# A change to a kernel

A Trainium2 kernel in raw Bass. Each change is traced through the code before it is run; then its result is given, and at the end why.

## The inputs

From the reference program:

~~~python
D_MODEL = 1024
BATCH = 1
SEQ = 256
DEPTH = 2
HEAD_DIM = 64
N_HEADS = D_MODEL // HEAD_DIM
N_MIXERS = 4
GROUP_HEADS = N_HEADS // N_MIXERS
GROUP_WIDTH = GROUP_HEADS * HEAD_DIM
D_FF = 4 * D_MODEL
NORM_EPS = 1e-6
Q_BLOCK = 128
NEG_INF = -1e30
FORCE = 1e30
TINY = 1e-30
N_BUCKETS = 32
MAX_DISTANCE = 128
N_BIAS_HEADS = 3 * GROUP_HEADS
MOBA_BLOCK = 256
MOBA_TOPK = 3
MOBA_Q_CHUNK = 64
NSA_KV_DIM = HEAD_DIM
CMP_LEN = 32
CMP_STRIDE = 16
CMP_HIDDEN = 256
SLC_LEN = 64
SLC_TOPN = 4
WINDOW = 512
DIFF_HALF = HEAD_DIM // 2
SPLIT_SIZES = ((GROUP_WIDTH,) * 3
               + (GROUP_WIDTH,) * 3
               + (GROUP_WIDTH,)
               + (NSA_KV_DIM,) * 6
               + (3 * GROUP_HEADS,)
               + (GROUP_WIDTH,) * 3)
D_IN = sum(SPLIT_SIZES)
GRID_W = 64
CTX_LEN = 256
N_MIXERS_2 = 3
CHUNK = 64
EPS = 1e-6
ALPHA = (2 * DEPTH) ** 0.25
BETA = (8 * DEPTH) ** -0.25
M_INNER = 2 * D_MODEL
M_HEADS = 4
M_DV = M_INNER // M_HEADS
M_DQK = M_DV // 2
def setup_inputs(seed=0):
    out = dict(first_inputs(seed))
    for name, value in second_inputs(seed + 1).items():
        if name != "x":
            out[name + "_2"] = value
    return out
def setup_inputs(seed=0):
    import zlib
    import numpy as np
    out = dict(_drawn_inputs(seed))
    spreads = {}
    factors = {'cmp_pos_k': 8.0,
     'cmp_pos_v': 3.117,
     'diff_lambda': 3.555,
     'ada_b_2': 5.054,
     'ffn_conv_b_2': 8.0,
     'm_conv_b_2': 8.0,
     'm_w_gates_2': 3.162,
     'm_norm_g_2': 8.0,
     'a_w_dq_2': 8.0,
     'a_q_norm_2': 8.0,
     'a_w_uq_2': 8.0,
     'a_w_dkv_2': 3.552,
     'a_kv_norm_2': 8.0,
     'a_w_out_2': 3.721}
    for name, (base, spread) in spreads.items():
        noise = np.random.default_rng([zlib.crc32(name.encode()), seed]).standard_normal(out[name].shape)
        drawn = base * np.exp(spread * noise) if base else spread * noise
        out[name] = jnp.asarray(drawn.astype(out[name].dtype))
    for name, factor in factors.items():
        out[name] = (out[name] * factor).astype(out[name].dtype)
    return out
~~~

## The kernel

This version passes the check below. Parts that the changes do not touch are left out, as marked.

~~~python
import math
from contextlib import ExitStack
import numpy as np
import concourse.bass as bass
from concourse import mybir
P = 128
F32 = mybir.dt.float32
ALU = mybir.AluOpType
ACT = mybir.ActivationFunctionType
AX = mybir.AxisListType.X
D = 1024
KD = D // P
T = 256
T2 = 2 * T
LAT = T
DEPTH = 2
EPS = 1e-6
NEG = -1e30
HD = 64
CMP_N = 15
SLOT = 2048
R = 2
BANKS = 8
SIDE = 4
CMP_W = 4
ADA_W = 24
SIDE_W = CMP_W + ADA_W
ALPHA = (2 * DEPTH) ** 0.25
NFF = 22
MIXER = 61 * 512 + 256
MH = 4
MK = 16
AH = 8
A_SCALE = 192 ** -0.5
OFF = (0, 512, 1024, 1280)
T_AT = (0, 0, T, T)
class Plan:
    def __init__(self):
        self.at, self.n = {}, 0
    def add(self, name, count=1):
        self.at[name] = self.n
        self.n += count
    def __call__(self, name, i=0):
        return self.at[name] + i
# ... lines 45 to 61 left out
UNITS = units()
NU = len(UNITS)
FR = mybir.dt.float32r
# ... lines 65 to 97 left out
def consts_layout():
    p = Plan()
    p.add("ident", 128)
    p.add("ones", 128)
    p.add("rope", 256)
    p.add("tri", 256)
    p.add("pick", 127)
    return p
PAR = params_layout()
PAR1 = params1_layout()
CON = consts_layout()
class Group:
    def __init__(self, name, tickets, K, T_, src, natural=False, fresh=None):
        self.fresh = fresh
        self.name, self.tickets, self.K, self.T, self.src, self.natural = name, tickets, K, T_, src, natural
        across = tickets // (T_ // P) * 4 if natural else tickets
        self.kc = next(c for c in (8, 4, 2) if c * across <= SLOT // P)
        self.slots = -(-K // self.kc)
class Stream:
    def __init__(self):
        self.w, self.g, self.split, self.q = {}, {}, [], 0
        self.n, self.chunks, self.raised = 0, [], 0
        self.cell, self.held = 0, [None] * 4
    def direct(self, name, count=1):
        self.w[name] = self.n
        self.n += count
# ... lines 124 to 126 left out
        g.w0, g.s0, g.q0 = self.n, len(self.split), self.q
# ... lines 128 to 253 left out
ST = stream_plan()
N = ticket_plan()
def W(name, i=0):
    return ST.w[name] + i
def G(*name):
    return ST.g[name if len(name) > 1 else name[0]]
class Count:
    def __init__(self):
        self.n = {}
    def __call__(self, sem, more=1):
        self.n[id(sem)] = self.n.get(id(sem), 0) + more
        return self.n[id(sem)]
def build(nc, tokens, stream, side, params, params1, consts, onehot, out, scratch):
    with ExitStack() as ctx:
        def sb(name, shape):
            return ctx.enter_context(nc.sbuf_tensor(name, shape, F32))
        def sem(name):
            return ctx.enter_context(nc.semaphore(name))
        bank = [ctx.enter_context(nc.psum_tensor(f"bank{i}", [P, 512], F32)) for i in range(BANKS)]
        ring = sb("ring", [P, R, SLOT])
        ws = ctx.enter_context(nc.sbuf_tensor("ws", [P, 2, 2, SLOT], FR))
        xs = ctx.enter_context(nc.sbuf_tensor("xs", [P, 2, 4 * T], FR))
        slot_full = [sem(f"slot_full{i}") for i in range(R)]
        side_full = [sem(f"side_full{i}") for i in range(SIDE)]
        w_high = sem("weights_high_ready")
        slot_done = sem("slot_done")
# ... lines 280 to 282 left out
        bank_full = [sem(f"bank_full{i}") for i in range(BANKS)]
        bank_free = [sem(f"bank_free{i}") for i in range(BANKS)]
# ... lines 285 to 290 left out
        stat = sb("stat", [P, 2, T2])
        A1 = MIXER
        arena = sb("arena", [P, A1])
        def region(off, shape):
            n = int(np.prod(shape))
            ap = arena[:, off:off + n]
            if len(shape) == 2:
                ap = ap.rearrange("p (a b) -> p a b", a=shape[0])
            if len(shape) == 3:
                ap = ap.rearrange("p (a b c) -> p a b c", a=shape[0], b=shape[1])
            return ap
        def par_at(name, i=0, n=1):
            return par[:, PAR(name, i):PAR(name, i) + n]
        def con_at(name, n):
            return con[:, CON(name):CON(name) + n]
        ident = con_at("ident", 128)
        ones = con_at("ones", 128)
# ... lines 308 to 340 left out
        def par1_at(name, i=0, n=1):
            return par1[:, PAR1(name, i):PAR1(name, i) + n]
# ... lines 343 to 352 left out
        hs = xm
        xc = region(o("xc"), (MK, T2))
        mv = region(o("v"), (4, MH * T2))
        mqk = region(o("qk"), (4, T2))
# ... lines 357 to 362 left out
        ctmp = region(o("xm"), (4, T2))
        graw = region(o("xm") + 4 * T2, (4, T2))
        fup = region(o("xm") + 8 * T2, (4, T2))
# ... lines 366 to 397 left out
        hs_ready = sem("mixer_output_ready")
        ln_ready = sem("layer_norm_ready")
        ffa_ready = sem("feed_forward_inner_ready")
        centre_ready = sem("centre_tap_ready")
# ... lines 402 to 412 left out
        rstd_ready = sem("rstd_ready")
# ... lines 414 to 429 left out
        def ps(n, lo=0, hi=512):
            return bank[n % BANKS][:, lo:hi]
        def side_at(j):
            return (j + 1) % SIDE
        SRC = {"mixed": mixed, "act": act, "xm": xm, "xc": xc, "hs": hs, "ckv": ckv, "cq": cq, "aoT": aoT}
        def source(g, k):
            if g.src in ("h", "ffa"):
                return (hT if g.src == "h" else ffa)[:, k, T2 - g.T:]
            return SRC[g.src][:, k, :]
        def split_x(q, i):
            return xs[:, i, ST.chunks[q][3] * T:ST.chunks[q][3] * T + ST.chunks[q][0].T]
        def chunk_end(q):
            g, k, raised = ST.chunks[q][:3]
            if k < g.K - 1:
                return chunk_done, raised
            n = N(g.name) + g.tickets - 1
            return bank_full[n % BANKS], n // BANKS + 1
        def follows(s_):
            return s_ + 1 < len(ST.split) and ST.split[s_ + 1][0] == ST.split[s_][0] + 1
        block = ctx.enter_context(nc.Block())
        @block.sync
        def _(sp):
# ... lines 452 to 456 left out
            for i in range(R):
                sp.dma_start(ring[:, i, :], stream[i]).then_inc(slot_full[i], 16)
            sp.wait_ge(bank_free[N("bias") % BANKS], N("bias") // BANKS + 1)
            sp.dma_start(scratch, relu[0:12, 0, :]).then_inc(dma_bv, 16)
# ... lines 461 to 466 left out
            def load(w):
                sp.wait_ge(slot_done, w - R + 1)
                sp.dma_start(ring[:, w % R, :], stream[w]).then_inc(slot_full[w % R], 16)
            def load_span(first, end):
                with sp.Fori(0, (end - first) // R) as turn:
                    for i in range(R):
                        sp.wait_ge(slot_done, turn * R + (first + i - R + 1))
                        sp.dma_start(ring[:, (first + i) % R, :], stream[turn * R + (first + i)]
                                     ).then_inc(slot_full[(first + i) % R], 16)
                for w in range(end - (end - first) % R, end):
                    load(w)
            def load_side(l, j):
                n = N(("rms1", l)) if j < SIDE else N(("hid", l), j - SIDE) if j < SIDE + CMP_W else N(("ada", l, j - SIDE - CMP_W))
                sp.wait_ge(bank_full[n % BANKS], n // BANKS + 1)
                sp.dma_start(side_slots[:, side_at(j), :], side[SIDE_W * l + j]).then_inc(side_full[side_at(j)], 16)
# ... lines 482 to 499 left out
        def _(pe):
            seen = Count()
            mm = nc.tensor.matmul
            def slot(w, kc):
                n = SLOT // kc
                return ring[:, w % R, 0:kc * n].rearrange("p (k n) -> p k n", k=kc)
            def side_weights(l, j, kc):
                pe.wait_ge(side_full[side_at(j)], 16 * (SIDE_W // SIDE * l + j // SIDE + 1))
                return side_slots[:, side_at(j), :].rearrange("p (k n) -> p k n", k=kc)
            def linear(g):
                N0 = N(g.name)
                for k in range(g.K):
                    w, j, q = g.w0 + k // g.kc, k % g.kc, g.q0 + k
                    if j == 0:
                        pe.wait_ge(slot_done, w + 1)
                    pe.wait_ge(x_done, q + 1)
                    cols = SLOT // g.kc
                    a = [ws[:, (g.s0 + k // g.kc) % 2, i, j * cols:(j + 1) * cols] for i in range(2)]
                    x = [split_x(q, i) for i in range(2)]
                    for p in range(g.tickets):
                        n = N0 + p
                        if k == 0:
                            if n >= BANKS:
                                pe.wait_ge(bank_free[n % BANKS], n // BANKS)
                        for i, (wi, xi) in enumerate(((0, 0), (0, 1), (1, 0))):
                            first, last = k == i == 0, k == g.K - 1 and i == 2
                            if not g.natural:
                                ins = mm(ps(n, 0, g.T), a[wi][:, p * P:(p + 1) * P], x[xi], start=first, stop=last)
                            else:
                                nh = g.tickets // (g.T // P)
                                width = 396 if nh == 2 and g.T == T and p % 2 else 512
                                ins = mm(ps(n, 0, width), x[xi][:, (p // nh) * P:(p // nh + 1) * P],
                                         a[wi][:, (p % nh) * 512:(p % nh) * 512 + width], start=first, stop=last)
                        if k == g.K - 1:
                            ins.then_inc(bank_full[n % BANKS], 1)
                        elif p == g.tickets - 1:
                            ins.then_inc(chunk_done, 1)
            def sum_squares(n, src, chunks, cols, stationary, by_chunk=False):
                if not by_chunk:
                    pe.wait_ge(sq_ready, seen(sq_ready))
                if n >= BANKS:
                    pe.wait_ge(bank_free[n % BANKS], n // BANKS)
                for k in range(chunks):
                    if by_chunk:
                        pe.wait_ge(sq_ready, seen(sq_ready))
                    ins = mm(ps(n, 0, cols), stationary, src(k), start=(k == 0), stop=(k == chunks - 1))
                ins.then_inc(bank_full[n % BANKS], 1)
# ... lines 547 to 693 left out
            for h in range(MH):
# ... lines 695 to 697 left out
                        pe.wait_ge(bank_free[n % BANKS], n // BANKS)
                    r = 32 * z + h
                    mm(ps(n), ident[0:64, r:r + 1].to_broadcast([64, P]), rows[0:64, 0, :], start=True, stop=True).then_inc(bank_full[n % BANKS], 1)
                linear(G("m_qk", h))
                for n in range(N(("m_qk", h)), N(("m_qk", h)) + 4):
                    pe.wait_ge(bank_free[n % BANKS], n // BANKS + 1)
                for st_ in range(4):
# ... lines 705 to 708 left out
                        ins = mm(ps(n, 0, T2 - T_AT[st_]), mqk[:, 2 + c, st_ * P:(st_ + 1) * P], mqk[:, c, T_AT[st_]:],
                                 start=(c == 0), stop=(c == 1))
                    ins.then_inc(bank_full[n % BANKS], 1)
                linear(G("m_og", h))
                pe.wait_ge(bank_free[N(("m_QK", h), 3) % BANKS], N(("m_QK", h), 3) // BANKS + 1)
                n = N(("m_den", h))
                if n >= BANKS:
# ... lines 716 to 719 left out
                        ins = mm(bank[n % BANKS][0:64, T_AT[st_]:T2], con[:, CON("pick") + 63 - r:CON("pick") + 127 - r],
                                 mP[:, z, OFF[st_]:OFF[st_] + T2 - T_AT[st_]], start=(z + st_ == 0), stop=(z == 1 and st_ == 3))
                ins.then_inc(bank_full[n % BANKS], 1)
                pe.wait_ge(rden_ready, seen(rden_ready))
                for z in range(2):
                    n = N(("m_rec", h), z)
                    if n >= BANKS:
                        pe.wait_ge(bank_free[n % BANKS], n // BANKS)
                    r = 32 * z + h
                    mm(ps(n), ident[0:64, r:r + 1].to_broadcast([64, P]), rows[0:64, 2, :], start=True, stop=True).then_inc(bank_full[n % BANKS], 1)
                pe.wait_ge(W_ready, seen(W_ready))
                for e in range(4):
                    n = N(("m_PV", h), e)
                    if n >= BANKS:
                        pe.wait_ge(bank_free[n % BANKS], n // BANKS)
                    for st_ in range(4):
                        ins = mm(ps(n, T_AT[st_], T2), mv[:, st_, h * T2 + e * P:h * T2 + (e + 1) * P],
                                 mP[:, 0, OFF[st_]:OFF[st_] + T2 - T_AT[st_]], start=(st_ == 0), stop=(st_ == 3))
                    ins.then_inc(bank_full[n % BANKS], 1)
                sum_squares(N(("m_rms", h)), lambda k: mqk[:, k, :], 4, T2, ones)
            linear(G("m_out"))
            def layer_norm(i, lo, name):
                n = N(("mean", i))
                if n >= BANKS:
                    pe.wait_ge(bank_free[n % BANKS], n // BANKS)
                for k in range(KD):
                    pe.wait_ge(bank_free[N(name, k) % BANKS], N(name, k) // BANKS + 1)
                    ins = mm(ps(n, 0, T2 - lo), ones, xT[:, k, lo:], start=(k == 0), stop=(k == KD - 1))
                ins.then_inc(bank_full[n % BANKS], 1)
                sum_squares(N(("var", i)), lambda k: sq2[:, k, lo:], KD, T2 - lo, ones, True)
            def ffn(l):
                for i in range((NFF // 2, 6)[l]):
                    linear(G("ffn_in", l, i))
                linear(G("ffn_out", l))
# ... lines 754 to 809 left out
        def _(act_):
# ... lines 811 to 816 left out
            def weights_to(s_):
                while fed["w"] <= s_:
                    i = fed["w"]
                    w = ST.split[i][0]
                    act_.wait_ge(slot_full[w % R], 16 * (w // R + 1))
                    if i >= 2:
                        act_.wait_ge(*chunk_end(ST.split[i - 2][1]))
                    do(ws[:, i % 2, 0, :], ring[:, w % R, :], ACT.Copy).then_inc(w_high, 1)
                    fed["w"] += 1
            def feed_to(q_):
                while fed["q"] <= q_:
                    q = fed["q"]
                    g, k, _, _, before = ST.chunks[q]
                    s_ = g.s0 + k // g.kc
                    weights_to(s_)
                    if g.src == "ffa":
                        act_.wait_ge(ffa_ready, NFF * g.name[1] + k + 1)
                    elif g.fresh is not None:
                        act_.wait_ge(h_ready, KD * g.fresh + k + 1)
                    if before is not None:
                        act_.wait_ge(*chunk_end(before))
                    do(split_x(q, 0), source(g, k), ACT.Copy).then_inc(x_high, 1)
                    fed["q"] += 1
                    if (k % g.kc == 1 or k == g.K - 1) and follows(s_):
                        weights_to(s_ + 1)
            def feed(g, more=0):
                feed_to(g.q0 + g.K - 1 + more)
            def squares(dst, src):
                do(dst, src, ACT.Square).then_inc(sq_ready, 1)
            def norm_squares(name):
                for k in range(KD):
                    if name:
                        act_.wait_ge(bank_free[N(name, k) % BANKS], N(name, k) // BANKS + 1)
                    squares(act[:, k, :], xT[:, k, LAT:])
            def rstd(n, cols, count):
                act_.wait_ge(bank_full[n % BANKS], n // BANKS + 1)
                do(stat[:, 1, 0:cols], ps(n, 0, cols), ACT.Ln, bias=eps[:, :], scale=1.0 / count).then_inc(bank_free[n % BANKS], 1)
                act_.wait_ge(bank_free[n % BANKS], n // BANKS + 1)
                do(stat[:, 0, 0:cols], stat[:, 1, 0:cols], ACT.Exp, scale=-0.5).then_inc(rstd_ready, 1)
            act_.wait_ge(bank_full[N("bias") % BANKS], N("bias") // BANKS + 1)
            do(relu[0:12, 0, :], bank[N("bias") % BANKS][0:12, :], ACT.Copy).then_inc(bank_free[N("bias") % BANKS], 1)
# ... lines 858 to 860 left out
            act_.wait_ge(bank_free[N("xT", KD - 1) % BANKS], N("xT", KD - 1) // BANKS + 1)
            do(cs[:, :], par_at("cond", 0, 16), ACT.Silu).then_inc(cs_ready, 1)
            for l in range(DEPTH):
                norm_squares(("down", l - 1) if l else None)
# ... lines 865 to 901 left out
                for i in range(NU + 3):
# ... lines 903 to 934 left out
                    if 0 <= i - 3 < NU and UNITS[i - 3]["last"]:
                        u, n = UNITS[i - 3], N(("O", l, i - 3))
                        act_.wait_ge(bank_full[n % BANKS], n // BANKS + 1)
                        half = slice(u["row"], u["row"] + 64)
                        do(mixed[half, u["chunk"], :], bank[n % BANKS][half, 0:T], ACT.Copy).then_inc(bank_free[n % BANKS], 1)
                act_.wait_ge(bank_free[N(("O", l, NU - 1)) % BANKS], N(("O", l, NU - 1)) // BANKS + 1)
                squares(relu[:, 0, :].rearrange("p (a b) -> p a b", a=2), mixed[:, 6:8, :])
# ... lines 942 to 959 left out
            def scale_residual(fresh, lo):
                act_.wait_ge(h_ready, KD * (fresh + 1))
                do(xT[:, :, lo:], xT[:, :, lo:], ACT.Copy, scale=ALPHA).then_inc(scaled_ready, 1)
            def centre_tap(dst, n, cols, w, b):
                return do(dst, ps(n, 0, cols), ACT.Identity, scale=w[:, 1:2], bias=b)
            for i in range(5):
                if i < 4:
                    nxt = G("m_up", i)
                for k in range(KD):
                    if i < 4:
                        feed_to(nxt.q0 + k)
                    if i and 2 <= k < 6:
                        j = 4 * (i - 1) + k - 2
                        act_.wait_ge(conv_ready, seen(conv_ready))
                        do(xc[:, j, :], mqk[:, j % 4, :], ACT.Silu).then_inc(silu_ready, 1)
                if i < 3:
                    feed_to(nxt.q0 + KD + 1)
# ... lines 977 to 996 left out
            act_.wait_ge(bank_full[n % BANKS], n // BANKS + 1)
            do(aT.rearrange("p a b -> p (a b)"), ps(n, 0, 256), ACT.Copy).then_inc(bank_free[n % BANKS], 1)
            for h in range(MH):
                feed(G("m_v", h), 1)
                for t in range(4):
                    n = N(("m_v", h), t)
                    act_.wait_ge(bank_full[n % BANKS], n // BANKS + 1)
                    do(mv[:, t, h * T2:(h + 1) * T2], ps(n), ACT.Copy).then_inc(bank_free[n % BANKS], 1)
                    if t == 1:
                        feed(G("m_v", h), 2)
            for h in range(MH):
                g = G("m_qk", h)
                for z, spans in enumerate((((0, 512), (640, 1280), (1408, 1536)), ((0, 128), (256, 1152), (1280, 1536)))):
                    feed_to(g.q0 + 5 + 5 * z)
                    act_.wait_ge(D_ready, seen(D_ready))
                    for lo, hi in spans:
# ... lines 1013 to 1015 left out
                for j in range(4):
                    n = N(("m_qk", h), j)
                    act_.wait_ge(bank_full[n % BANKS], n // BANKS + 1)
                    (do(mqk[:, j, :], ps(n), ACT.Copy, scale=1.0 if j < 2 else 1.0 / 16)).then_inc(bank_free[n % BANKS], 1)
                feed(G("m_og", h), int(h < 3))
                for j in range(4):
# ... lines 1022 to 1024 left out
                act_.wait_ge(bank_free[N(("m_PV", h), 3) % BANKS], N(("m_PV", h), 3) // BANKS + 1)
                do(mqk.rearrange("p a b -> p (a b)"), hs[:, 4 * h:4 * h + 4, :].rearrange("p a b -> p (a b)"), ACT.Square
                   ).then_inc(sq_ready, 1)
                rstd(N(("m_rms", h)), T2, T2)
            act_.wait_ge(hs_ready, MH)
            feed(G("m_out"))
            def layer_norm(i, lo):
                for k in range(KD):
                    act_.wait_ge(centred_ready, KD * i + k + 1)
                    squares(sq2[:, k, lo:], xT[:, k, lo:])
                rstd(N(("var", i)), T2 - lo, D)
            def ffn(l, lo):
                groups, per = ((NFF // 2, 2), (6, 4))[l]
                for i in range(groups + 1):
                    last = i == groups
                    nxt = G("ffn_out", l) if last else G("ffn_in", l, i)
                    before = G("ffn_in", l, i - 1).tickets // 2 if i else 0
                    for k in range(KD):
                        feed_to(nxt.q0 + k)
                        if 2 <= k < 2 + before:
                            j = per * (i - 1) + k - 2
                            c = ctmp[:, j % 4, lo:]
                            act_.wait_ge(conv_ready, seen(conv_ready))
                            do(c, c, ACT.Silu).then_inc(act_silu, 1)
                    if last:
                        feed(nxt)
                        continue
                    feed_to(nxt.q0 + KD + 1)
                    if i == 0:
                        scale_residual((5, 7)[l], lo)
                    for p in range(nxt.tickets // 2):
                        j = per * i + p
                        n = N(nxt.name) + 2 * p
                        act_.wait_ge(bank_full[n % BANKS], n // BANKS + 1)
                        if j >= 4:
                            act_.wait_ge(ffa_ready, NFF * l + j - 3)
                        centre_tap(ctmp[:, j % 4, lo:], n, T2 - lo, par_at(("fconv_w", l), 3 * j, 3), par_at(("fconv_b", l), j)
                                   ).then_inc(centre_ready, 1)
                        do(graw[:, j % 4, lo:], ps(n, 0, T2 - lo), ACT.Copy).then_inc(bank_free[n % BANKS], 1)
                        n += 1
                        act_.wait_ge(bank_full[n % BANKS], n // BANKS + 1)
                        do(fup[:, j % 4, lo:], ps(n, 0, T2 - lo), ACT.Copy).then_inc(bank_free[n % BANKS], 1)
            layer_norm(0, 0)
            ffn(0, 0)
            layer_norm(1, 0)
# ... lines 1070 to 1134 left out
        def _(dve):
# ... lines 1136 to 1140 left out
            def weights_to(s_):
                while fed["w"] <= s_:
                    i = fed["w"]
                    w = ST.split[i][0]
                    dve.wait_ge(w_high, i + 1)
                    v.tensor_tensor(ws[:, i % 2, 1, :], ring[:, w % R, :], ws[:, i % 2, 0, :].bitcast(F32), ALU.subtract
                                    ).then_inc(slot_done, 1)
                    fed["w"] += 1
            def feed_to(q_):
                while fed["q"] <= q_:
                    q = fed["q"]
                    g, k, _, _, before = ST.chunks[q]
                    s_ = g.s0 + k // g.kc
                    weights_to(s_)
                    if g.src == "ffa":
                        dve.wait_ge(ffa_ready, NFF * g.name[1] + k + 1)
                    elif g.fresh is not None:
                        dve.wait_ge(h_ready, KD * g.fresh + k + 1)
                    dve.wait_ge(x_high, q + 1)
                    v.tensor_tensor(split_x(q, 1), source(g, k), split_x(q, 0).bitcast(F32),
                                    ALU.subtract).then_inc(x_done, 1)
                    fed["q"] += 1
                    if (k % g.kc == 1 or k == g.K - 1) and follows(s_):
                        weights_to(s_ + 1)
            def feed(g, more=0):
                feed_to(g.q0 + g.K - 1 + more)
            def normed(gain, g):
                dve.wait_ge(rstd_ready, seen(rstd_ready))
                for k in range(KD + 2):
                    if k < KD:
                        stt(hT[:, k, LAT:], xT[:, k, LAT:], par_at(gain, k), stat[:, 0, 0:T], ALU.mult, ALU.mult
                            ).then_inc(h_ready, 1)
                    if k >= 2:
                        feed_to(g.q0 + k - 2)
# ... lines 1175 to 1180 left out
            for l in range(DEPTH):
# ... lines 1182 to 1188 left out
                dve.wait_ge(lam_exp, seen(lam_exp))
                v.tensor_tensor(lam[:, 4:5], lam[:, 3:4], lam[:, 2:3], ALU.subtract).then_inc(dve_own, 1)
                dve.wait_ge(dve_own, own(dve_own))
                v.tensor_scalar(lam[:, 5:6], lam[:, 4:5], -lam_init, None, ALU.add).then_inc(dve_own, 1)
                dve.wait_ge(dve_own, own(dve_own))
                v.tensor_scalar(lam[:, 6:7], par_at(("subln", l)), 1.0 - lam_init, None, ALU.mult).then_inc(dve_own, 1)
                dve.wait_ge(dve_own, own(dve_own))
                for i in range(3):
# ... lines 1197 to 1302 left out
                def residual(name):
                    for g in range(KD):
                        n = N((name, l), g)
                        dve.wait_ge(bank_full[n % BANKS], n // BANKS + 1)
                        v.tensor_tensor(xT[:, g, LAT:], xT[:, g, LAT:], ps(n, 0, T), ALU.add).then_inc(bank_free[n % BANKS], 1)
# ... lines 1308 to 1324 left out
            def mod_at(l, part, k, seg):
                c = 2 * (KD * part + k) + 1 - seg
                return mod[:, l, c:c + 1]
            def modulate(l, part, k, segs=(0, 1)):
                for seg in segs:
                    t = slice(seg * T, seg * T + T)
                    ins = v.tensor_scalar(hT[:, k, t], xT[:, k, t], mod_at(l, part + 1, k, seg), mod_at(l, part, k, seg),
                                          ALU.mult, ALU.add)
                ins.then_inc(h_ready, 1)
            def outer_taps(dst, src, w, segs):
                d3, s3 = (a.rearrange("p (a b) -> p a b", a=segs) for a in (dst, src))
                stt(d3[:, :, 1:T], s3[:, :, 0:T - 1], w[:, 0:1], d3[:, :, 1:T], ALU.mult, ALU.add).then_inc(dve_own, 1)
                dve.wait_ge(dve_own, own(dve_own))
                stt(d3[:, :, 0:T - 1], s3[:, :, 1:T], w[:, 2:3], d3[:, :, 0:T - 1], ALU.mult, ALU.add).then_inc(conv_ready, 1)
            dve.wait_ge(rstd_ready, seen(rstd_ready))
            for k in range(KD + 3):
                if k < KD:
# ... lines 1342 to 1363 left out
            v.tensor_scalar(grow[0:64, 0, :], bank[n % BANKS][0:64, :], par_at("b_gates")[0:64, :], None, ALU.add
                            ).then_inc(slot_done, 1)
            v.tensor_scalar(grow[64:128, 0, :], bank[n % BANKS][64:128, :], par_at("b_gates")[64:128, :], None,
                                    ALU.add).then_inc(bank_free[n % BANKS], 1)
# ... lines 1368 to 1371 left out
            def both_ways(dst, a, b, base, op0, op1):
                f = slice(base, base + 32)
                g = slice(base + 32, base + 64)
                v.tensor_tensor_scan(dst[f, :], a[f, :], b[f, :], 0.0, op0, op1)
                v.tensor_tensor_scan(dst[g, 0:T][:, ::-1], a[g, 0:T][:, ::-1], b[g, 0:T][:, ::-1], 0.0, op0, op1).then_inc(dve_own, 1)
                dve.wait_ge(dve_own, own(dve_own))
                v.tensor_tensor_scan(dst[g, T:T2][:, ::-1], a[g, T:T2][:, ::-1], b[g, T:T2][:, ::-1], dst[g, 0:1],
                                              op0, op1).then_inc(dve_own, 1)
                dve.wait_ge(dve_own, own(dve_own))
            both_ways(grow[:, 3, :], grow[:, 2, :], grow[:, 1, :], 64, ALU.add, ALU.subtract)
            v.tensor_copy(grow[0:64, 4, :], grow[64:128, 3, :]).then_inc(dve_own, 1)
            dve.wait_ge(dve_own, own(dve_own))
            v.tensor_tensor(grow[0:64, 5, :], grow[0:64, 0, :], grow[0:64, 4, :], ALU.subtract).then_inc(dve_own, 1)
            dve.wait_ge(dve_own, own(dve_own))
            both_ways(rows[:, 0, :], grow[:, 5, :], grow[:, 5, :], 0, ALU.max, ALU.max)
# ... lines 1387 to 1392 left out
            for h in range(MH):
                feed(G("m_v", h), 2)
            spans = (((0, 512), (128, 512), (256, 512), (384, 512)), ((0, 512), (0, 512), (256, 384), (256, 512)))
            for h in range(MH):
                g = G("m_qk", h)
                feed_to(g.q0 + 1)
                v.memset(mP[:, 0, 512:640], 0.0)
# ... lines 1400 to 1415 left out
                        ins = v.tensor_tensor(mP[:, z, d:d + P], mP[:, z, d:d + P], con_at("tri", 256)[:, z * P:(z + 1) * P],
                                              ALU.max)
                    ins.then_inc(D_ready, 1)
                feed(g, 2)
                for z in range(2):
                    dve.wait_ge(E_ready, seen(E_ready))
                    for s_ in range(4):
# ... lines 1423 to 1427 left out
                        if z == 1:
                            ins.then_inc(bank_free[n % BANKS], 1)
                dve.wait_ge(bank_free[n % BANKS], n // BANKS + 1)
                feed(G("m_og", h), int(h < 3))
                n = N(("m_den", h))
                dve.wait_ge(bank_full[n % BANKS], n // BANKS + 1)
                dn = bank[n % BANKS][0:64, :]
                stt(rows[0:64, 2, :], dn, -1.0, rows[0:64, 1, :], ALU.mult, ALU.max).then_inc(dve_own, 1)
                dve.wait_ge(dve_own, own(dve_own))
                v.tensor_tensor(rows[0:64, 2, :], dn, rows[0:64, 2, :], ALU.max).then_inc(bank_free[n % BANKS], 1)
                dve.wait_ge(bank_free[n % BANKS], n // BANKS + 1)
                v.reciprocal(rows[0:64, 2, :], rows[0:64, 2, :]).then_inc(rden_ready, 1)
                for z in range(2):
                    n = N(("m_rec", h), z)
                    dve.wait_ge(bank_full[n % BANKS], n // BANKS + 1)
                    for s_ in range(4):
                        p_ = mP[:, z, OFF[s_]:OFF[s_] + T2 - T_AT[s_]]
                        ins = v.tensor_tensor(p_, p_, ps(n, T_AT[s_], T2), ALU.mult)
                    ins.then_inc(bank_free[n % BANKS], 1)
                dve.wait_ge(bank_free[n % BANKS], n // BANKS + 1)
                v.tensor_tensor(mP[:, 0, :], mP[:, 0, :], mP[:, 1, :], ALU.add).then_inc(W_ready, 1)
                for e in range(4):
                    n = N(("m_PV", h), e)
                    dve.wait_ge(bank_full[n % BANKS], n // BANKS + 1)
                    dve.wait_ge(bank_free[N(("m_og", h), e) % BANKS], N(("m_og", h), e) // BANKS + 1)
                    v.tensor_tensor(hs[:, 4 * h + e, :], ps(n), og[:, e, :], ALU.mult).then_inc(bank_free[n % BANKS], 1)
                dve.wait_ge(rstd_ready, seen(rstd_ready))
                for e in range(4):
                    k = 4 * h + e
                    ins = stt(hs[:, k, :], hs[:, k, :], par_at("m_norm", k), stat[:, 0, :], ALU.mult, ALU.mult)
                ins.then_inc(hs_ready, 1)
                dve.wait_ge(hs_ready, own(hs_ready))
            def residual2(name, l, part, segs):
                feed(G(*name) if isinstance(name, tuple) else G(name))
                dve.wait_ge(scaled_ready, seen(scaled_ready))
                for g in range(KD):
                    n = N(name, g)
                    dve.wait_ge(bank_full[n % BANKS], n // BANKS + 1)
                    for seg in segs:
                        t = slice(seg * T, seg * T + T)
                        ins = stt(xT[:, g, t], ps(n, (seg - segs[0]) * T, (seg - segs[0] + 1) * T), mod_at(l, part, g, seg),
                                  xT[:, g, t], ALU.mult, ALU.add)
                    ins.then_inc(bank_free[n % BANKS], 1)
                dve.wait_ge(bank_free[n % BANKS], n // BANKS + 1)
            def layer_norm(i, l, s_, lo, mod_by=None, g=None):
                n = N(("mean", i))
                dve.wait_ge(bank_full[n % BANKS], n // BANKS + 1)
                for k in range(KD):
                    stt(xT[:, k, lo:], ps(n, 0, T2 - lo), -1.0 / D, xT[:, k, lo:], ALU.mult, ALU.add).then_inc(centred_ready, 1)
                dve.wait_ge(centred_ready, own(centred_ready, KD))
                v.tensor_copy(scrap[:, 0:1], ps(n, 0, 1)).then_inc(bank_free[n % BANKS], 1)
                dve.wait_ge(rstd_ready, seen(rstd_ready))
                for k in range(KD + 4):
                    if k < KD:
                        stt(xT[:, k, lo:], xT[:, k, lo:], par_at(("ln_g", l, s_), k), stat[:, 0, 0:T2 - lo], ALU.mult, ALU.mult
                            ).then_inc(dve_own, 1)
                    if 1 <= k <= KD:
                        dve.wait_ge(dve_own, own(dve_own))
                        v.tensor_scalar(xT[:, k - 1, lo:], xT[:, k - 1, lo:], par_at(("ln_b", l, s_), k - 1), None, ALU.add
                                        ).then_inc(ln_ready, 1)
                    if 2 <= k <= KD + 1 and g:
                        dve.wait_ge(ln_ready, own(ln_ready))
                        modulate(*mod_by, k - 2, (0, 1) if lo == 0 else (1,))
                    if k >= 4 and g:
                        feed_to(g.q0 + k - 4)
            def ffn(l, segs):
                lo = segs[0] * T
                groups, per = ((NFF // 2, 2), (6, 4))[l]
                for i in range(groups + 1):
                    last = i == groups
                    nxt = G("ffn_out", l) if last else G("ffn_in", l, i)
                    before = G("ffn_in", l, i - 1).tickets // 2 if i else 0
                    for k in range(KD):
                        feed_to(nxt.q0 + k)
                        if 1 <= k < 1 + before:
                            j = per * (i - 1) + k - 1
                            n = N(G("ffn_in", l, i - 1).name) + 2 * (k - 1)
                            dve.wait_ge(centre_ready, seen(centre_ready))
                            dve.wait_ge(bank_free[n % BANKS], n // BANKS + 1)
                            outer_taps(ctmp[:, j % 4, lo:], graw[:, j % 4, lo:], par_at(("fconv_w", l), 3 * j, 3), len(segs))
                        if 3 <= k < 3 + before:
                            j = per * (i - 1) + k - 3
                            n = N(G("ffn_in", l, i - 1).name) + 2 * (k - 3) + 1
                            dve.wait_ge(act_silu, seen(act_silu))
                            dve.wait_ge(bank_free[n % BANKS], n // BANKS + 1)
                            v.tensor_tensor(ffa[:, j, lo:], ctmp[:, j % 4, lo:], fup[:, j % 4, lo:], ALU.mult
                                            ).then_inc(ffa_ready, 1)
                    if not last:
                        feed_to(nxt.q0 + KD + 1)
            residual2("m_out", 0, 2, (0, 1))
            layer_norm(0, 0, 0, 0, (0, 3), G("ffn_in", 0, 0))
            ffn(0, (0, 1))
# ... lines 1520 to 1525 left out
            def rotate(dst, n, lo):
                v.tensor_tensor(rt[0:64, 0, :], bank[n % BANKS][0:64, lo:lo + T], rope[0:64, :], ALU.mult)
                v.tensor_tensor(rt[0:64, 1, :], bank[n % BANKS][64:128, lo:lo + T], rope[64:128, :], ALU.mult).then_inc(dve_own, 1)
                dve.wait_ge(dve_own, own(dve_own))
                return v.tensor_tensor(dst, rt[0:64, 0, :], rt[0:64, 1, :], ALU.add)
# ... lines 1531 to 1533 left out
            feed(G("a_dq"))
            dve.wait_ge(rstd_ready, seen(rstd_ready))
            for k in range(2):
                ins = stt(ckv[:, k, :], ckv[:, k, :], par_at("kv_norm", k), stat[:, 0, :], ALU.mult, ALU.mult)
            ins.then_inc(ckn_ready, 1)
            dve.wait_ge(ckn_ready, own(ckn_ready))
            dve.wait_ge(rstd_ready, seen(rstd_ready))
            for k in range(3):
                ins = stt(cq[:, k, :], cq[:, k, :], par_at("q_norm", k), stat[:, 0, 0:T], ALU.mult, ALU.mult)
# ... lines 1543 to 1574 left out
    def put(name, a):
        c[:, CON(name):CON(name) + a.shape[1]] = a
# ... lines 1577 to 1599 left out
def cols(v):
    return np.asarray(v).reshape(-1, P).T
def pack_params1(x, strict, cmask):
    a = np.zeros((P, PAR1.n), np.float32)
    def put(name, v):
        v = np.asarray(v)
        a[:v.shape[0], PAR1(name):PAR1(name) + v.shape[1]] = v
# ... lines 1607 to 1620 left out
def pack_params(x):
    a = np.zeros((P, PAR.n), np.float32)
    def put(name, v):
        v = np.asarray(v)
        a[:v.shape[0], PAR(name):PAR(name) + v.shape[1]] = v
    for l in range(DEPTH):
        put(("g_attn", l), cols(x["norm_attn"][l]))
        put(("g_mlp", l), cols(x["norm_mlp"][l]))
        put(("subln", l), np.tile(x["diff_subln"][l], 2)[:, None])
# ... lines 1630 to 1652 left out
    def put(w, a, kc=None, s=s):
        k = a.shape[0] // P
        full = np.zeros((kc or k, P, SLOT // (kc or k)), np.float32)
        full[:k, :, :a.shape[1]] = a.reshape(k, P, a.shape[1])
        s[w] = full.transpose(1, 0, 2).reshape(P, SLOT)
    def group(name, *parts):
        g = ST.g[name]
        m = np.concatenate(parts, 1)
        for j in range(g.slots):
            rows = m[j * g.kc * P:(j + 1) * g.kc * P]
            put(g.w0 + j, rows, g.kc)
    for l in range(DEPTH):
        w = np.asarray(x["w_in"][l])
        def c(lo, n):
            return w[:, lo:lo + n]
# ... lines 1668 to 1685 left out
        per = (4, 8)[l]
# ... lines 1687 to 1692 left out
    gates = np.zeros((MK * P, P), np.float32)
# ... lines 1694 to 1716 left out
def kernel(**inputs):
# ... lines 1718 to 1731 left out
    args = [nc.dram_tensor(name, a.shape, F32, kind="ExternalInput").ap() for name, a in arrays.items()]
    args.append(nc.dram_tensor("out_0", (1, T, D), F32, kind="ExternalOutput").ap())
    args.append(nc.dram_tensor("bias_vectors", (12, 512), F32, kind="Internal").ap())
# ... lines 1735 to 1738 left out
~~~

## The check

Each version is built for the chip and then run in the instruction-level simulator with its race detector on. The run must end, and the outputs must be finite and agree with the reference within bounds. A version can fail by a data race, a semaphore race, a deadlock, NaN or inf, wrong values, a read of memory that it has not written, or a refusal by the build. The simulator fills memory that was never written with NaN and refuses most reads of bytes that still belong to an earlier tile. The race detector takes semaphore waits and drains, with what follows from them, as order. Queue order serves between TensorE's matmuls and transposes, except in the row-tile case below; on another engine it does not order a compute instruction's write after an earlier compute instruction's read, whatever the distance. It also counts as data races, when nothing orders them, two engines on one PSUM bank and 32-partition quadrant, reads included; two matmuls from different row tiles of one tiling mode into one bank and quadrant; and two Pool instructions in which different Q7 cores both read or both write the same 16 partitions, the cores being counted from each operand's start partition. A wait on an engine's compute instruction covers its earlier compute instructions. Most reads of SBUF or PSUM bytes last written under another tensor's name are refused, padding included.

## Change 1, to the kernel above

~~~diff
--- before.py
+++ after.py
@@ -506,9 +506,9 @@
             def side_weights(l, j, kc):
                 pe.wait_ge(side_full[side_at(j)], 16 * (SIDE_W // SIDE * l + j // SIDE + 1))
                 return side_slots[:, side_at(j), :].rearrange("p (k n) -> p k n", k=kc)
-            def linear(g):
+            def linear(g, first=0, end=None):
                 N0 = N(g.name)
-                for k in range(g.K):
+                for k in range(first, g.K if end is None else end):
                     w, j, q = g.w0 + k // g.kc, k % g.kc, g.q0 + k
                     if j == 0:
                         pe.wait_ge(slot_done, w + 1)
@@ -698,7 +698,10 @@
                         pe.wait_ge(bank_free[n % BANKS], n // BANKS)
                     r = 32 * z + h
                     mm(ps(n), ident[0:64, r:r + 1].to_broadcast([64, P]), rows[0:64, 0, :], start=True, stop=True).then_inc(bank_full[n % BANKS], 1)
-                linear(G("m_qk", h))
+                linear(G("m_qk", h), 0, 4)
+                if h:
+                    sum_squares(N(("m_rms", h - 1)), lambda k: mqk[:, k, :], 4, T2, ones)
+                linear(G("m_qk", h), 4)
                 for n in range(N(("m_qk", h)), N(("m_qk", h)) + 4):
                     pe.wait_ge(bank_free[n % BANKS], n // BANKS + 1)
                 for st_ in range(4):
@@ -709,7 +712,7 @@
                         ins = mm(ps(n, 0, T2 - T_AT[st_]), mqk[:, 2 + c, st_ * P:(st_ + 1) * P], mqk[:, c, T_AT[st_]:],
                                  start=(c == 0), stop=(c == 1))
                     ins.then_inc(bank_full[n % BANKS], 1)
-                linear(G("m_og", h))
+                linear(G("m_og", h), 0, 3)
                 pe.wait_ge(bank_free[N(("m_QK", h), 3) % BANKS], N(("m_QK", h), 3) // BANKS + 1)
                 n = N(("m_den", h))
                 if n >= BANKS:
@@ -720,6 +723,7 @@
                         ins = mm(bank[n % BANKS][0:64, T_AT[st_]:T2], con[:, CON("pick") + 63 - r:CON("pick") + 127 - r],
                                  mP[:, z, OFF[st_]:OFF[st_] + T2 - T_AT[st_]], start=(z + st_ == 0), stop=(z == 1 and st_ == 3))
                 ins.then_inc(bank_full[n % BANKS], 1)
+                linear(G("m_og", h), 3, 5)
                 pe.wait_ge(rden_ready, seen(rden_ready))
                 for z in range(2):
                     n = N(("m_rec", h), z)
@@ -727,6 +731,7 @@
                         pe.wait_ge(bank_free[n % BANKS], n // BANKS)
                     r = 32 * z + h
                     mm(ps(n), ident[0:64, r:r + 1].to_broadcast([64, P]), rows[0:64, 2, :], start=True, stop=True).then_inc(bank_full[n % BANKS], 1)
+                linear(G("m_og", h), 5)
                 pe.wait_ge(W_ready, seen(W_ready))
                 for e in range(4):
                     n = N(("m_PV", h), e)
@@ -736,7 +741,7 @@
                         ins = mm(ps(n, T_AT[st_], T2), mv[:, st_, h * T2 + e * P:h * T2 + (e + 1) * P],
                                  mP[:, 0, OFF[st_]:OFF[st_] + T2 - T_AT[st_]], start=(st_ == 0), stop=(st_ == 3))
                     ins.then_inc(bank_full[n % BANKS], 1)
-                sum_squares(N(("m_rms", h)), lambda k: mqk[:, k, :], 4, T2, ones)
+            sum_squares(N(("m_rms", MH - 1)), lambda k: mqk[:, k, :], 4, T2, ones)
             linear(G("m_out"))
             def layer_norm(i, lo, name):
                 n = N(("mean", i))
@@ -821,7 +826,9 @@
                     act_.wait_ge(slot_full[w % R], 16 * (w // R + 1))
                     if i >= 2:
                         act_.wait_ge(*chunk_end(ST.split[i - 2][1]))
-                    do(ws[:, i % 2, 0, :], ring[:, w % R, :], ACT.Copy).then_inc(w_high, 1)
+                    for half in range(2):
+                        c = slice(half * SLOT // 2, (half + 1) * SLOT // 2)
+                        do(ws[:, i % 2, 0, c], ring[:, w % R, c], ACT.Copy).then_inc(w_high, 1)
                     fed["w"] += 1
             def feed_to(q_):
                 while fed["q"] <= q_:
@@ -997,15 +1004,16 @@
             act_.wait_ge(bank_full[n % BANKS], n // BANKS + 1)
             do(aT.rearrange("p a b -> p (a b)"), ps(n, 0, 256), ACT.Copy).then_inc(bank_free[n % BANKS], 1)
             for h in range(MH):
-                feed(G("m_v", h), 1)
+                feed(G("m_v", h), 2)
                 for t in range(4):
                     n = N(("m_v", h), t)
                     act_.wait_ge(bank_full[n % BANKS], n // BANKS + 1)
                     do(mv[:, t, h * T2:(h + 1) * T2], ps(n), ACT.Copy).then_inc(bank_free[n % BANKS], 1)
-                    if t == 1:
-                        feed(G("m_v", h), 2)
             for h in range(MH):
                 g = G("m_qk", h)
+                feed_to(g.q0 + 3)
+                if h:
+                    rstd(N(("m_rms", h - 1)), T2, T2)
                 for z, spans in enumerate((((0, 512), (640, 1280), (1408, 1536)), ((0, 128), (256, 1152), (1280, 1536)))):
                     feed_to(g.q0 + 5 + 5 * z)
                     act_.wait_ge(D_ready, seen(D_ready))
@@ -1025,7 +1033,7 @@
                 act_.wait_ge(bank_free[N(("m_PV", h), 3) % BANKS], N(("m_PV", h), 3) // BANKS + 1)
                 do(mqk.rearrange("p a b -> p (a b)"), hs[:, 4 * h:4 * h + 4, :].rearrange("p a b -> p (a b)"), ACT.Square
                    ).then_inc(sq_ready, 1)
-                rstd(N(("m_rms", h)), T2, T2)
+            rstd(N(("m_rms", MH - 1)), T2, T2)
             act_.wait_ge(hs_ready, MH)
             feed(G("m_out"))
             def layer_norm(i, lo):
@@ -1041,6 +1049,19 @@
                     before = G("ffn_in", l, i - 1).tickets // 2 if i else 0
                     for k in range(KD):
                         feed_to(nxt.q0 + k)
+                        if 1 <= k < 1 + before:
+                            p = k - 1
+                            j = per * (i - 1) + p
+                            n = N(G("ffn_in", l, i - 1).name) + 2 * p
+                            act_.wait_ge(bank_full[n % BANKS], n // BANKS + 1)
+                            if j >= 4:
+                                act_.wait_ge(ffa_ready, NFF * l + j - 3)
+                            centre_tap(ctmp[:, j % 4, lo:], n, T2 - lo, par_at(("fconv_w", l), 3 * j, 3),
+                                       par_at(("fconv_b", l), j)).then_inc(centre_ready, 1)
+                            do(graw[:, j % 4, lo:], ps(n, 0, T2 - lo), ACT.Copy).then_inc(bank_free[n % BANKS], 1)
+                            n += 1
+                            act_.wait_ge(bank_full[n % BANKS], n // BANKS + 1)
+                            do(fup[:, j % 4, lo:], ps(n, 0, T2 - lo), ACT.Copy).then_inc(bank_free[n % BANKS], 1)
                         if 2 <= k < 2 + before:
                             j = per * (i - 1) + k - 2
                             c = ctmp[:, j % 4, lo:]
@@ -1048,22 +1069,8 @@
                             do(c, c, ACT.Silu).then_inc(act_silu, 1)
                     if last:
                         feed(nxt)
-                        continue
-                    feed_to(nxt.q0 + KD + 1)
-                    if i == 0:
+                    elif i == 0:
                         scale_residual((5, 7)[l], lo)
-                    for p in range(nxt.tickets // 2):
-                        j = per * i + p
-                        n = N(nxt.name) + 2 * p
-                        act_.wait_ge(bank_full[n % BANKS], n // BANKS + 1)
-                        if j >= 4:
-                            act_.wait_ge(ffa_ready, NFF * l + j - 3)
-                        centre_tap(ctmp[:, j % 4, lo:], n, T2 - lo, par_at(("fconv_w", l), 3 * j, 3), par_at(("fconv_b", l), j)
-                                   ).then_inc(centre_ready, 1)
-                        do(graw[:, j % 4, lo:], ps(n, 0, T2 - lo), ACT.Copy).then_inc(bank_free[n % BANKS], 1)
-                        n += 1
-                        act_.wait_ge(bank_full[n % BANKS], n // BANKS + 1)
-                        do(fup[:, j % 4, lo:], ps(n, 0, T2 - lo), ACT.Copy).then_inc(bank_free[n % BANKS], 1)
             layer_norm(0, 0)
             ffn(0, 0)
             layer_norm(1, 0)
@@ -1142,9 +1149,11 @@
                 while fed["w"] <= s_:
                     i = fed["w"]
                     w = ST.split[i][0]
-                    dve.wait_ge(w_high, i + 1)
-                    v.tensor_tensor(ws[:, i % 2, 1, :], ring[:, w % R, :], ws[:, i % 2, 0, :].bitcast(F32), ALU.subtract
-                                    ).then_inc(slot_done, 1)
+                    for half in range(2):
+                        c = slice(half * SLOT // 2, (half + 1) * SLOT // 2)
+                        dve.wait_ge(w_high, 2 * i + half + 1)
+                        ins = v.tensor_tensor(ws[:, i % 2, 1, c], ring[:, w % R, c], ws[:, i % 2, 0, c].bitcast(F32), ALU.subtract)
+                    ins.then_inc(slot_done, 1)
                     fed["w"] += 1
             def feed_to(q_):
                 while fed["q"] <= q_:
@@ -1393,6 +1402,12 @@
             for h in range(MH):
                 feed(G("m_v", h), 2)
             spans = (((0, 512), (128, 512), (256, 512), (384, 512)), ((0, 512), (0, 512), (256, 384), (256, 512)))
+            def normed_head(h):
+                dve.wait_ge(rstd_ready, seen(rstd_ready))
+                for k in range(4 * h, 4 * h + 4):
+                    ins = stt(hs[:, k, :], hs[:, k, :], par_at("m_norm", k), stat[:, 0, :], ALU.mult, ALU.mult)
+                ins.then_inc(hs_ready, 1)
+                dve.wait_ge(hs_ready, own(hs_ready))
             for h in range(MH):
                 g = G("m_qk", h)
                 feed_to(g.q0 + 1)
@@ -1416,6 +1431,9 @@
                         ins = v.tensor_tensor(mP[:, z, d:d + P], mP[:, z, d:d + P], con_at("tri", 256)[:, z * P:(z + 1) * P],
                                               ALU.max)
                     ins.then_inc(D_ready, 1)
+                    feed_to(g.q0 + 5 + 5 * z)
+                    if h and z == 0:
+                        normed_head(h - 1)
                 feed(g, 2)
                 for z in range(2):
                     dve.wait_ge(E_ready, seen(E_ready))
@@ -1428,7 +1446,8 @@
                         if z == 1:
                             ins.then_inc(bank_free[n % BANKS], 1)
                 dve.wait_ge(bank_free[n % BANKS], n // BANKS + 1)
-                feed(G("m_og", h), int(h < 3))
+                gates = G("m_og", h)
+                feed_to(gates.q0 + 3)
                 n = N(("m_den", h))
                 dve.wait_ge(bank_full[n % BANKS], n // BANKS + 1)
                 dn = bank[n % BANKS][0:64, :]
@@ -1437,6 +1456,7 @@
                 v.tensor_tensor(rows[0:64, 2, :], dn, rows[0:64, 2, :], ALU.max).then_inc(bank_free[n % BANKS], 1)
                 dve.wait_ge(bank_free[n % BANKS], n // BANKS + 1)
                 v.reciprocal(rows[0:64, 2, :], rows[0:64, 2, :]).then_inc(rden_ready, 1)
+                feed_to(gates.q0 + 5)
                 for z in range(2):
                     n = N(("m_rec", h), z)
                     dve.wait_ge(bank_full[n % BANKS], n // BANKS + 1)
@@ -1444,19 +1464,17 @@
                         p_ = mP[:, z, OFF[s_]:OFF[s_] + T2 - T_AT[s_]]
                         ins = v.tensor_tensor(p_, p_, ps(n, T_AT[s_], T2), ALU.mult)
                     ins.then_inc(bank_free[n % BANKS], 1)
+                    if z == 0:
+                        feed_to(gates.q0 + 6)
                 dve.wait_ge(bank_free[n % BANKS], n // BANKS + 1)
                 v.tensor_tensor(mP[:, 0, :], mP[:, 0, :], mP[:, 1, :], ALU.add).then_inc(W_ready, 1)
+                feed(gates, int(h < MH - 1))
                 for e in range(4):
                     n = N(("m_PV", h), e)
                     dve.wait_ge(bank_full[n % BANKS], n // BANKS + 1)
                     dve.wait_ge(bank_free[N(("m_og", h), e) % BANKS], N(("m_og", h), e) // BANKS + 1)
                     v.tensor_tensor(hs[:, 4 * h + e, :], ps(n), og[:, e, :], ALU.mult).then_inc(bank_free[n % BANKS], 1)
-                dve.wait_ge(rstd_ready, seen(rstd_ready))
-                for e in range(4):
-                    k = 4 * h + e
-                    ins = stt(hs[:, k, :], hs[:, k, :], par_at("m_norm", k), stat[:, 0, :], ALU.mult, ALU.mult)
-                ins.then_inc(hs_ready, 1)
-                dve.wait_ge(hs_ready, own(hs_ready))
+            normed_head(MH - 1)
             def residual2(name, l, part, segs):
                 feed(G(*name) if isinstance(name, tuple) else G(name))
                 dve.wait_ge(scaled_ready, seen(scaled_ready))
@@ -1512,8 +1530,6 @@
                             dve.wait_ge(bank_free[n % BANKS], n // BANKS + 1)
                             v.tensor_tensor(ffa[:, j, lo:], ctmp[:, j % 4, lo:], fup[:, j % 4, lo:], ALU.mult
                                             ).then_inc(ffa_ready, 1)
-                    if not last:
-                        feed_to(nxt.q0 + KD + 1)
             residual2("m_out", 0, 2, (0, 1))
             layer_norm(0, 0, 0, 0, (0, 3), G("ffn_in", 0, 0))
             ffn(0, (0, 1))
~~~

### Trace

1. Hunks in order.
   - PE `linear` gains `first`, `end`.
   - PE: `m_qk` split 0..4 / 4..16 around `sum_squares(("m_rms", h-1))`. `m_og` split 0..3, 3..5, 5.. around `m_den` and `m_rec`. The last `m_rms` moves after the loop. Touches banks, `mqk`, `mP`, `rows`.
   - ACT `weights_to`: two halves of `ws[:, i % 2, 0, :]`, `w_high` +2 per split.
   - ACT `m_v`: feeds 2 ahead before evacuating.
   - ACT `m_qk`: `feed_to(g.q0 + 3)`, then `rstd` of head h-1; the last head comes after the loop.
   - ACT `ffn`: evacuation of group i moves into the feeding loop of group i+1 (`ctmp`, `graw`, `fup`, `bank_free`, `centre_ready`); the prefetch `feed_to(nxt.q0 + KD + 1)` goes.
   - DVE `weights_to`: halves, waits `2*i+half+1`.
   - DVE: `normed_head`, finer feeds in the `m_qk` and `m_og` phases.
   - DVE `ffn`: prefetch removed.

2. Weight halves. ACT raises `w_high` to 2i+1 and 2i+2; DVE waits `2 * i + half + 1`, the same values. SLOT/2 = 1024, so c = 0:1024 and 1024:2048, covering the slot. `slot_done` rises once, on the second subtraction, and a wait on it covers the first. Does the ACT overwrite of `ws` race PE? `act_.wait_ge(*chunk_end(ST.split[i - 2][1]))` still precedes both halves, and DVE follows through `w_high`. Closed.

3. `m_rms` delayed. Printed PE order per head: two broadcasts, `m_qk` 4, `m_QK` 4, `m_og` 4, `m_den` 1, `m_rec` 2, `m_PV` 4, `m_rms` 1. `ticket_plan` is left out. If it follows that order, with `m_rms`(h-1) = r, the broadcasts are r+1, r+2 and `m_qk` is r+3..r+6: banks distinct from r's. r+8 is a `m_QK` ticket, which waits for r to be freed by `rstd`.
   Is `mqk` overwritten before PE reads the squares? ACT writes `mqk` for head h after `bank_full` of `m_qk`(h), whose last matmuls PE issues after the `m_rms` matmuls; matmuls complete in program order by the Trainium skill's TensorE page. Closed.

4. Can head h stall? ACT `feed_to(q0+3)`: wide chunks hold 2 of 4 cells, so chunk 2 needs PE chunk 0 and chunk 3 needs PE chunk 1. DVE supplies 0 in `feed(gates, 1)` and 1 in `feed_to(g.q0 + 1)`. PE needs 2 and 3 before `m_rms`; DVE gives them, then waits at chunk 4, in `feed_to(g.q0 + 5)`, for ACT. ACT gets `bank_full` of `m_rms`, raises `rstd_ready`, feeds 4 and 5; DVE goes on to `normed_head(h-1)`. No cycle.
   Is `stat` rewritten under DVE? The next `rstd` follows `sq_ready`, which follows `bank_free` of `m_PV` 3, which DVE raises after `normed_head(h-1)`. Closed.

5. `m_og` splits (feeds point to K = 8). PE 0..2 need x_done up to 2; DVE `feed_to(gates.q0 + 3)` gives them. `m_den` then lets DVE reach `rden_ready`. PE chunk 4 needs DVE `feed_to(+5)`: ACT chunk 5 needs PE chunk 3, available. `m_rec` comes next; PE chunk 5 is fed by `feed_to(+5)` too, 6 and 7 by `feed_to(+6)` and `feed(gates, ..)`. `m_og`, `m_den` and `m_rec` take seven banks (4+1+2). Closed. The `m_v` change waits only on PE chunks 14 and 15 of its own group; PE's banks for it were freed two groups before. Closed.

6. `ffn(0)`: per = 2, 4 tickets a group, so two groups fit in 8 banks. i = 1: ACT k = 0, 1 feeds chunks 0, 1, then evacuates p = 0. k = 2 feeds chunk 2 (needs PE chunk 0 of group 1). Group 1 uses the four banks other than group 0's, so PE is not blocked by group 0. ACT then takes p = 1 and Silu j = 0, after DVE's taps at k = 1. DVE k = 3 waits `act_silu` 1, given at ACT k = 2. No cycle. For j = 4, `ffa_ready` 1 was given two groups earlier.

7. `ffn(1)`: `groups, per = (6, 4)`. `j = per * i + p` with p over `tickets // 2` implies 8 tickets in a full group. `Group`: the largest c with c * 8 <= SLOT // P = 16 is kc = 2, so K = 8 takes 4 slots. One group's 8 tickets fill all 8 banks.
   PE, group 1, k = 0: for p = 0..7 it runs `pe.wait_ge(bank_free[n % BANKS], n // BANKS)`. Ticket p needs group 0's ticket p freed. The chunk ends (`chunk_done` at `p == g.tickets - 1`) only when all eight are free.
   Who frees group 0? The only releases are ACT's `graw` and `fup` copies, now in iteration i = 1: tickets 0, 1 at k = 1; 2, 3 at k = 2; 4, 5 at k = 3; 6, 7 at k = 4. Each comes after `feed_to(nxt.q0 + k)` of that k.

8. Does any feed up to k = 4 need PE to finish chunk 0 of group 1? `feed_to` at k = 3: 3 % 2 == 1, so if `follows(s_)` holds it runs `weights_to(s_ + 1)`, the split of chunks 4, 5. That split uses the `ws` half of chunks 0, 1, and ACT waits `chunk_end(ST.split[i - 2][1])`, the end of the split two before, whose chunks are 0, 1 of group 1. At that moment only group 0's tickets 0..3 are free. PE stands in chunk 0 at p = 4, waiting for ticket 4, whose release lies behind ACT's wait. That is a cycle.
   Could `follows` be false? Then chunk 4 itself calls `weights_to` at k = 4 with the same wait, before p = 3 frees tickets 6, 7, and PE stands at p = 6. Separately, `xs` has four cells of T, so chunk 4 also waits on the chunk holding its cell, chunk 0 if narrow. All routes close the cycle.

9. Is it saved elsewhere? DVE raises no `bank_free` in `ffn` before `residual2`. `stream_plan` is left out, but double-buffered `ws` is printed (`i % 2`), and four splits must pass through two halves. Before the change the whole evacuation loop ran after only `feed_to(nxt.q0 + KD + 1)`, chunks 0 and 1 of the next group, so all banks were freed before any such wait. The call of `ffn` for l = 1 is in left-out lines, but its parameters `(5, 7)[l]` and `(6, 4)` are printed.

10. Weighing. The attention-phase reordering and the half splits close. The fault is the evacuation of second-layer groups moved behind the feeding of chunks that need PE to have entered the next group, with all eight banks still held. It depends on no timing: ACT waits for PE's chunk end, PE waits for ACT's `bank_free`, and DVE waits for ACT. Forecast: the run stops in `ffn` of layer 1, at i = 1.

Verdict before the run: it deadlocks (chance of passing: 4 in 100).

### Result

The version deadlocked.

~~~text
DeadlockException: Deadlock detected!
simulate(): machine quiescent with 42 timeline(s) still parked — deadlock:
  core 0 I-11391: parked on SemWait { wait: SyncWait { sync_type: semaphore, id: 119, ant_name: Some("bank_free0"), wait_mode: sem_ge_imm, wait_value: Some(68), wait_reg: None }, receive_overhead_ns: 29 }
  core 0 I-11
~~~

## Trying a fix

The cut message shows a wait for `bank_free0` to reach 68; the cut hides the other waits. Step 8 finds the cycle in layer 1: eight tickets per group, released one pair per `k` by `p = k - 1`, while `feed_to` needs PE's chunk end. The same line likely stops layer 0 first, at `last`. There `ffn_out` has eight tickets, and group 10 still holds four of its banks. ACT frees one pair at k = 1. At k = 2 its 512-wide chunk needs the `xs` cells of chunk 0. PE cannot end chunk 0 until the second pair is free, and that release stands behind ACT's wait. Both places need every release of the previous group after chunks 0 and 1 and before chunk 2. A cure for eight-ticket `ffn_in` groups alone would leave `ffn_out`.

~~~diff
--- before.py
+++ after.py
@@ -1050,6 +1050,5 @@
                     for k in range(KD):
                         feed_to(nxt.q0 + k)
-                        if 1 <= k < 1 + before:
-                            p = k - 1
+                        for p in range(before if k == 1 else 0):
                             j = per * (i - 1) + p
                             n = N(G("ffn_in", l, i - 1).name) + 2 * p
~~~

At k = 1 ACT has fed only chunks 0 and 1, whose cells and weight halves wait on the previous group, so all pairs are freed before any wait on PE's new chunk 0. That order around the feeds is the one of the passing kernel. The `ffa_ready` values waited on come from older groups, and DVE's waits keep their counts. What remains is a fault hidden behind this stop, such as a user of `w_high` in left-out lines, which is less likely. Chance of passing: 90 in 100.

The patched version passed the check.

The run ends with agreeing outputs; the patched version was not run on a chip. The patch cures the fault by emptying the previous group at k = 1. It adds order that layer 0's `ffn_in` groups, with two pairs each, do not need, and gives up the spreading of their releases over k = 1 and 2. In `ffn` it brings back ACT's order of the passing kernel, apart from the place of `scale_residual`; the rest of the change stays. The try's "Both places need every release of the previous group after chunks 0 and 1 and before chunk 2" is too strict. The releases must only come before ACT's first wait for the end of a chunk of the new group, and may come before chunks 0 and 1. If the chunks of layer 1 are narrow, that first wait is for the weight split in `feed_to` at k = 3, after chunk 2. The `xs` cells rest on left-out lines.

## Why change 1 failed

The rule: ACT may not wait for the end of a chunk of the next group while it still holds banks that PE needs to begin that group, if the release comes later in ACT's own order. It follows from the printed waits in `linear` and `feed_to`. Before the change, the whole evacuation ran after `feed_to(nxt.q0 + KD + 1)`, that is, after chunks 0 and 1 only. The cycle is made of the code's own semaphore waits between ACT and PE, so a chip should hang too (not run).

The trace in hindsight. The forecast of a deadlock was right, but the site named is likely not the first. Steps 7 and 8 found the mechanism in layer 1, where all eight banks are held. Step 6, "No cycle", was tested at i = 1 only and missed the eight-ticket `ffn_out` at i = 11. If the left-out cell plan is as described, step 10's "the run stops in `ffn` of layer 1, at i = 1" names too late a place. Steps 3, 7 and 8 lean partly on the left-out `ticket_plan` and `stream_plan`. The patched version keeps the attention reordering and the weight halves, so their closings stand in the simulator.

To carry over. When the release of PSUM banks moves behind operand feeding for the next group, compare the banks held with the banks that group's first chunk needs, for each layer and for the last iteration, where the next group may be wider.
